# A change to a kernel

A Trainium2 kernel in raw Bass. Each change is traced through the code before it is run; then its result is given, and at the end why.

## The inputs

From the reference program:

~~~python
D_MODEL = 1024
BATCH = 1
SEQ = 128
DEPTH = 1
DEC_BATCH = 1
DEC_SEQ = 512
PAST_LEN = 128
GRID_W = 64
D_CONV = D_MODEL // 2
CONV_GROUPS = 8
CONV_WIDTH = 3
GLA_HEADS = 4
GLA_DV = (D_MODEL - D_CONV) // GLA_HEADS
GLA_DK = GLA_DV // 2
GLA_DK_TOT = GLA_HEADS * GLA_DK
GLA_DV_TOT = GLA_HEADS * GLA_DV
GLA_LOW_RANK = 16
GLA_TAU = 16.0
GLA_CHUNK = 64
N_EXPERTS = 16
EC_CAPACITY_FACTOR = 2
D_EXPERT = 1024
N_MOD = 6
EPS = 1e-6
SPLIT_SIZES = (D_CONV, D_CONV, D_CONV, GLA_DK_TOT, GLA_DK_TOT, GLA_DV_TOT, GLA_DV_TOT, 2 * GLA_LOW_RANK)
P_TOT = 3 * D_CONV + 2 * GLA_DK_TOT + 2 * GLA_DV_TOT + 2 * GLA_LOW_RANK
kernel_name = "hybrid_conv_gla_ec_moe_diffusion_step"
_drawn_inputs = setup_inputs
def setup_inputs(seed: int = 0) -> dict:
    key = jax.random.key(seed)
    ks = jax.random.split(key, 24)
    nrm = lambda k, shape, s: jax.random.normal(k, shape, jnp.float32) * s
    D = D_MODEL
    return {
        "x_prompt": nrm(ks[0], (BATCH, SEQ, D), 1.0),
        "x_sample": nrm(ks[1], (DEC_BATCH, DEC_SEQ, D), 1.0),
        "state_gla_fwd": nrm(ks[2], (DEC_BATCH, DEPTH, GLA_HEADS, GLA_DK, GLA_DV), 0.5),
        "state_gla_bwd": nrm(ks[3], (DEC_BATCH, DEPTH, GLA_HEADS, GLA_DK, GLA_DV), 0.5),
        "c": nrm(ks[4], (DEC_BATCH, D), 1.0),
        "c_ctx": nrm(ks[5], (D,), 1.0),
        "w_mod": nrm(ks[6], (DEPTH, D, N_MOD * D), 0.5 * D ** -0.5),
        "b_mod": nrm(ks[7], (DEPTH, N_MOD * D), 0.02),
        "g_norm1": 1.0 + nrm(ks[8], (DEPTH, D), 0.02),
        "g_norm2": 1.0 + nrm(ks[9], (DEPTH, D), 0.02),
        "w_in": nrm(ks[10], (DEPTH, D, P_TOT), D ** -0.5),
        "w_conv": nrm(ks[11], (DEPTH, CONV_WIDTH, D_CONV), CONV_WIDTH ** -0.5),
        "b_conv": nrm(ks[12], (DEPTH, D_CONV), 0.02),
        "w_a_up_f": nrm(ks[13], (DEPTH, GLA_LOW_RANK, GLA_DK_TOT), GLA_LOW_RANK ** -0.5),
        "b_a_f": 1.0 + nrm(ks[14], (DEPTH, GLA_DK_TOT), 0.5),
        "w_a_up_b": nrm(ks[15], (DEPTH, GLA_LOW_RANK, GLA_DK_TOT), GLA_LOW_RANK ** -0.5),
        "b_a_b": 1.0 + nrm(ks[16], (DEPTH, GLA_DK_TOT), 0.5),
        "g_gla_norm": 1.0 + nrm(ks[17], (DEPTH, GLA_HEADS, GLA_DV), 0.02),
        "w_out": nrm(ks[18], (DEPTH, D, D), D ** -0.5),
        "w_router": nrm(ks[19], (DEPTH, D, N_EXPERTS), D ** -0.5),
        "w_gate": nrm(ks[20], (DEPTH, N_EXPERTS, D, D_EXPERT), D ** -0.5),
        "w_up": nrm(ks[21], (DEPTH, N_EXPERTS, D, D_EXPERT), D ** -0.5),
        "w_down": nrm(ks[22], (DEPTH, N_EXPERTS, D_EXPERT, D), D_EXPERT ** -0.5),
        "g_final": 1.0 + nrm(ks[23], (D,), 0.02),
    }
def setup_inputs(seed=0):
    import zlib
    import numpy as np
    out = dict(_drawn_inputs(seed))
    spreads = {}
    factors = {'state_gla_fwd': 8.0,
     'state_gla_bwd': 8.0,
     'g_norm2': 7.779,
     'b_conv': 8.0,
     'g_gla_norm': 8.0,
     'g_final': 2.898}
    for name, (base, spread) in spreads.items():
        noise = np.random.default_rng([zlib.crc32(name.encode()), seed]).standard_normal(out[name].shape)
        drawn = base * np.exp(spread * noise) if base else spread * noise
        out[name] = __import__('jax').numpy.asarray(drawn.astype(out[name].dtype))
    for name, factor in factors.items():
        out[name] = (out[name] * factor).astype(out[name].dtype)
    return out
~~~

## The kernel

This version passes the check below. Parts that the changes do not touch are left out, as marked.

~~~python
from contextlib import ExitStack
import concourse.bass as bass
from concourse import mybir
F32 = mybir.dt.float32
F32R = mybir.dt.float32r
U32 = mybir.dt.uint32
I32 = mybir.dt.int32
ALU = mybir.AluOpType
ACT = mybir.ActivationFunctionType
AX = mybir.AxisListType
P = 128
D = 1024
KC = D // P
T_LAT, T_CTX = 512, 128
T = T_LAT + T_CTX
NT = T // P
# ... lines 17 to 24 left out
E = 16
CAP_L, CAP_C = 2 * T_LAT // E, 2 * T_CTX // E
SLOTS = CAP_L + CAP_C
# ... lines 28 to 58 left out
W_XR = W_HI + 16384
# ... lines 60 to 77 left out
def first_phase_jobs():
# ... lines 79 to 84 left out
    jobs += ["xb0", "att0", "att1", "mod8", "xb1", "modT8", "rb", "o0", "att2", "rbT", "o1", "xb2", "att3", "oT0"]
    jobs += ["oT1", "o2", "att4", "xb3", "o3", "oT2", "g1_0", "o4", "oT3", "oT4"]
    jobs += ["wo0", "wo1", "x2T0", "x2T1", "lp0", "wo2", "lg0", "lp1", "lg1", "x2T2", "wo3", "lp2", "lg2", "x2T3", "lp3", "lg3", "eR", "pT", "g1_1", "sel", "selg", "wo4", "g2_0", "g2_1",
             "x2T4", "lp4", "lg4", "pTc", "ixTc", "ixT", "pcT"]
    return jobs
KV_PAIRS = [(0, 7), (1, 6), (2, 5), (3, 4), (8, 9)]
JOBS = first_phase_jobs()
# ... lines 92 to 99 stand in the diff
    names += [n for n in JOBS[JOBS.index("modT0b"):JOBS.index("wo0")] if n not in OPENED and n not in LATE]
    return names + LATE + [n for n in JOBS[JOBS.index("wo4") + 1:] if n not in UNCLAIMED]
CLAIMS = claims_in_order()
def place_jobs():
    last = [None] * 4
    at = CLAIMS.index
    def ended(pair):
        name = last[pair]
        return (-1, pair) if name is None else (at(HELD.get(name, name)), at(name) if name not in HELD else len(CLAIMS) + at(name))
    for name in CLAIMS:
        free = [p for p in range(4) if ended(p)[0] < at(name)]
        pair = FORCED[name] if name in FORCED else min(free, key=ended)
        PAIR[name], BEFORE[name] = pair, last[pair]
# ... lines 113 to 115 left out
assert sorted(CLAIMS + UNCLAIMED) == sorted(JOBS)
# ... lines 117 to 131 left out
def last_job(unit):
    if unit in ("mod0", "mod1", "mod2", "mod3"):
        return unit + "b"
    return CHUNK_JOBS[unit][3] if unit in CHUNK_JOBS else "wo4" if unit[:2] == "wo" else unit
# ... lines 136 to 142 left out
def job(name):
    return JOBS.index(name)
def build(nc, x_prompt, x_sample, s_fwd, s_bwd, c, c_ctx, w_mod, b_mod, g_norm1, g_norm2, w_in, w_conv, b_conv,
# ... lines 146 to 148 left out
    with ctx:
        def at(name, offset, shape, dt=F32):
            return nc.alloc_sbuf_tensor_at(name, shape, dt, offset=offset)
        def sem(name):
            return ctx.enter_context(nc.semaphore(name))
# ... lines 154 to 163 left out
        ident = small("ident", [P, P])
# ... lines 165 to 176 left out
        gather_idx = small("gather_idx", [P, E], U32)
# ... lines 178 to 215 left out
        xr = at("xr", W_XR, [P, 2, D])
# ... lines 217 to 239 left out
        y_rows = at("y_rows", B_YL, [SLOTS, D])
# ... lines 241 to 250 left out
        RTK = B_YL
# ... lines 252 to 255 left out
        first_hot = at("first_hot", W_YT + 2560 * 6, [P, NT - 1, CAP_L])
        lower = at("lower", W_YT + 2560 * 7, [P, P])
        places = at("places", W_YT + 2560 * 7 + 512, [P, CAP_L])
        probsT = at("probsT", RTK + 512, [E, T])
        probs_half = at("probs_half", RTK + 512, [48, 2 * P])
        merge = at("merge", RTK + 1536, [E, 4, CAP_L])
# ... lines 262 to 265 left out
        selr = at("selr", RTK + 5120, [E, 5, P])
# ... lines 267 to 270 left out
        hn = nc.dram_tensor("hn", [T, D], F32, kind="Internal").ap()
# ... lines 272 to 275 left out
        pairs = [ctx.enter_context(nc.psum_tensor(f"pair{i}", [P, 2 * 512], F32)) for i in range(4)]
        names = """job_done prm_in tail_in decay_in st_in const_ready mask_ready param_ready silu_ready o_root
# ... lines 278 to 282 left out
            smax_ready probs_ready probsT_ready selr_ready idx_ready wo4_read x2c_ready rootc_ready ctx_scaled xTc_done xT_first state_out fin_state dve_chain act_chain
# ... lines 284 to 287 left out
        (job_done, prm_in, tail_in, decay_in, st_in, const_ready, mask_ready, param_ready, silu_ready, o_root,
# ... lines 289 to 293 left out
         exp_ready, smax_ready, probs_ready, probsT_ready, selr_ready, idx_ready, wo4_read, x2c_ready, rootc_ready, ctx_scaled, xTc_done, xT_first, state_out, fin_state, dve_chain,
# ... lines 295 to 308 left out
        hn_out = [sem(f"hn_out{i}") for i in range(2)]
        read_by = {"prm": [(param_ready, 1)], "prm2": [(param_ready, 2)], "alow": [(alow_ready, 1)], "pT": [(probsT_ready, 1)]}
        for i, u in enumerate(MOD_ORDER):
            read_by[f"mod{u}"] = [(modrow_ready, i + 1)]
            read_by[f"modT{u}"] = [(mod_sum, i + 1)]
        for t in range(NT):
            read_by[f"xT{t}"] = [(hT_low, t + 1), (hT_high, t + 1)]
            read_by[f"v{t}"] = [(v_sb_ready, t + 1)]
            read_by[f"att{t}"] = [(att_double, t + 1), (att_ready, 2 * (t + 1))]
            read_by[f"o{t}"] = [(o_sq, t + 1), (o_norm, t + 1)]
            read_by[f"oT{t}"] = [(yb_ready, t + 1)]
            read_by[f"wo{t}"] = [(wo_read, 2 * t + 2)]
            read_by[f"x2T{t}"] = [(h2_low, t + 1), (h2_high, t + 1)]
            read_by[f"lg{t}"] = [(lg_ready, t + 1)]
        read_by["wo4"] = [(wo4_read, 1), (wo_read, 2 * NT - 1)]
        read_by["eR"] = [(selr_ready, 1)]
        read_by["sel"] = [(idx_ready, 2)]
        read_by["rb"] = [(rb_ready, 1)]
# ... lines 327 to 333 stand in the diff
            read_by[f"la{h}"] = [(abs_ready, h + 1), (min_ready, h + 1)]
            read_by[f"ks{h}"] = [(ksT_ready, h + 1)]
            read_by[f"og{h}"] = [(og_act, h + 1)]
        for j in range(CH):
            read_by[f"xc{j}"] = [(xc_ready, j + 1)]
            read_by[f"xv{j}"] = [(u_ready, j + 1)]
            read_by[f"xb{j}"] = [(ya_ready, j + 1)]
        for i in range(len(KV_PAIRS)):
            read_by[f"kv{i}"] = [(kv_ready, i + 1)]
        for v in range(2):
            read_by[f"g1_{v}"] = [(g1_ready, v + 1)]
            read_by[f"g2_{v}"] = [(g2_ready, v + 1)]
# ... lines 346 to 349 left out
        def tile(t):
            return slice(t * P, (t + 1) * P)
        def tokens_raw(k):
            return raw[k // (KC // 2)][:, k % (KC // 2), :]
        def claim(pe, name):
            if BEFORE[name]:
                for signal, value in read_by[BEFORE[name]]:
                    pe.wait_ge(signal, value)
            return pairs[PAIR[name]]
        def claim_last(pe, pair):
            for signal, value in read_by[LAST_ON[pair]]:
                pe.wait_ge(signal, value)
        def result(eng, name):
            eng.wait_ge(job_done, job(name) + 1)
            return pairs[PAIR[name]]
# ... lines 365 to 368 left out
        gate_ps, up_ps = pairs[0][:, 0:512], pairs[0][:, 512:1024]
        ctx_ps, sc_ps = pairs[1][:, 0:512], pairs[1][:, 512:1024]
        sums_ps = [sc_ps[:, 0:1], pairs[2][:, 0:1]]
        y_ps = [pairs[3][:, 0:512], pairs[3][:, 512:1024]]
# ... lines 373 to 379 left out
        def xT_ps(kk):
            o = kk // 4 * 512 + kk % 4 * SLOTS
            return pairs[2][:, o:o + SLOTS]
        block = ctx.enter_context(nc.Block())
        @block.sync
        def _(sp):
            def load_unit(n):
                name = UNITS[n]
                place, turns = unit_place(name)
                if turns:
                    last = max(i for i in range(n) if PLACES[i] == place)
                    sp.wait_ge(job_done, job(last_job(UNITS[last])) + 1)
# ... lines 392 to 431 left out
            sp.wait_ge(job_done, job("mod11") + 1)
# ... lines 433 to 440 left out
            sp.wait_ge(job_done, job("o4") + 1)
# ... lines 442 to 451 left out
            def load_part(n, j):
                src = (w_gate, w_up)[n % 2][0, n // 6, n % 6 // 2 * 512:n % 6 // 2 * 512 + 512, :]
                sp.wait_ge(sums_out[j], 32)
                sp.wait_ge(job_done, job(f"x2T{j}") + 1)
# ... lines 456 to 468 left out
            for j in range(3):
                load_part(BY_ROWS, j)
            sp.wait_ge(wo_half, NT)
            load_rows(4)
# ... lines 473 to 480 stand in the diff
            load_part(BY_ROWS, 3)
            sp.wait_ge(job_done, job("lg4") + 1)
            sp.wait_ge(sums_ctx, 32)
            load_rows(9)
            for n in range(TURNS, 6 * (E - 1)):
                load_later(n)
            sp.dma_start(gfin[:, :], g_final.partition_broadcast(P)).then_inc(gfin_in, 16)
            for n in range(6 * (E - 1), 6 * E):
                load_later(n)
# ... lines 490 to 503 left out
        def _(pool):
# ... lines 505 to 515 left out
            link(g.memset(ident[:, :], 0.0))
            g.affine_select(out=ident[:, :], in_=ident[:, :], compare_op=ALU.not_equal, fill=1.0, base=0,
# ... lines 518 to 533 left out
            pool.wait_ge(job_done, job("la3") + 1)
# ... lines 535 to 537 left out
            pool.wait_ge(job_done, job("lg2") + 1)
            g.iota(probs_t[:, :, E:E + 1], pattern=[[P, NT], [0, 1]], base=0, channel_multiplier=1,
                   allow_small_or_imprecise_dtypes=True)
            g.iota(places[:, :], pattern=[[1, CAP_L]], base=0, channel_multiplier=0, allow_small_or_imprecise_dtypes=True)
# ... lines 542 to 546 left out
            link(g.tensor_copy(gather_idx[:, :], fill_rows[:, :]))
            g.memset(selr[:, 3:5, :], 0.0).then_inc(pad_ready, 1)
            g.iota(pad_rows[:, :].rearrange("e (b s) -> e b s", s=32), pattern=[[1, 4], [4, 32]], base=4 * (T_CTX - CAP_C) + 4 * CAP_C,
                   channel_multiplier=0, allow_small_or_imprecise_dtypes=True).then_inc(pad_ready, 1)
            pool.wait_ge(idx_ready, 1)
            pool.wait_ge(hn_out[0], 32)
            pool.wait_ge(hn_out[1], 32)
            g.indirect_dma_start(xs[0:CAP_L, 0, :], None, hn[0:T_LAT, :],
                                 bass.IndirectOffsetOnAxis(ap=gather_idx[0:CAP_L, 0:1], axis=0)).then_inc(xs_full[0], 16)
# ... lines 556 to 558 left out
            link(g.tensor_tensor(xr[:, 0, cols], xr[:, 0, cols], gate1b[:, 1, cols], ALU.mult))
            pool.wait_ge(x_in[NT - 1], 32)
            g.tensor_tensor(x_sb[:, NT - 1, cols], x_sb[:, NT - 1, cols], xr[:, 0, cols], ALU.add).then_inc(x2c_ready, 1)
# ... lines 562 to 566 left out
            def gather(e):
# ... lines 568 to 572 left out
                g.indirect_dma_start(xs[:, e % 2, :], None, hn[:, :],
                                     bass.IndirectOffsetOnAxis(ap=gather_idx[:, e:e + 1], axis=0)
                                     ).then_inc(xs_full[e % 2], 16)
            def add_rows(e):
                pool.wait_ge(yl_ready, e + 1)
                pool.wait_ge(yc_ready, e + 1)
                if e:
# ... lines 580 to 589 stand in the diff
            for e in range(E - 1):
                if e + 2 < E:
                    gather(e + 2)
                add_rows(e)
# ... lines 594 to 613 left out
        def _(act):
# ... lines 615 to 635 left out
            def mod_row(u):
                pp = result(act, f"mod{u}")
                i = MOD_ORDER.index(u)
                if i >= 2:
                    act.wait_ge(job_done, job(f"modT{MOD_ORDER[i - 2]}") + 1)
                n = mod_width(u)
                a.activation(mod_rows[:, i % 2, 0:n], pp[:, 0:n], ACT.Copy).then_inc(modrow_ready, 1)
            def square_sum(t):
                a.activation(xr[:, t % 2, :], x_sb[:, t, :], ACT.Square, scale=D ** -0.5, accum_out=rms[:, 0, t:t + 1]
# ... lines 645 to 657 left out
            def tile_low(t):
                pp = result(act, f"xT{t}")
                a.activation(raw[0][:, :, tile(t)], pp[:, 0:512].rearrange("p (k n) -> p k n", n=P), ACT.Copy
                             ).then_inc(hT_low, 1)
            def split_hi(name, j):
# ... lines 663 to 667 left out
                if name[:2] == "wo":
                    act.wait_ge(job_done, job(f"xb{j}" if name == "wo0" else "xb3") + 1)
                elif name == "qk":
                    act.wait_ge(job_done, job("mod2a") + 1)
                else:
                    act.wait_ge(job_done, job(CHUNK_JOBS[CHUNK_UNITS[CHUNK_UNITS.index(name) - 1]][j]) + 1)
# ... lines 674 to 833 left out
            def doubled(t):
                pp = result(act, f"att{t}")
                if t >= 2:
                    act.wait_ge(job_done, job(f"o{t - 2}") + 1)
# ... lines 838 to 856 left out
            def mixed_hi(t):
                act.wait_ge(yb_ready, t + 1)
                act.wait_ge(ya_ready, CH)
                act.wait_ge(job_done, job("att4" if t < 2 else f"wo{t - 2}") + 1)
# ... lines 861 to 883 left out
            def store_rows(t):
                act.wait_ge(xr_ready, NT + t + 1)
                act.dma_start(hn[tile(t), :], xr[:, t % 2, :]).then_inc(hn_out[t % 2], 16)
                act.dma_start(sum_l[tile(t), :], x_sb[:, t, :]).then_inc(sums_out[t], 16)
            def h2_turn(t, half=0):
                pp = result(act, f"x2T{t}")
                if t >= 2:
                    act.wait_ge(job_done, job(f"lg{t - 2}") + 1)
# ... lines 892 to 894 left out
            def router_parts(t):
                act.wait_ge(job_done, job(f"lp{t}") + 1)
                if t >= 2:
                    act.wait_ge(job_done, job(f"lg{t - 2}") + 1)
                a.activation(parts[:, t % 2, :], pairs[PAIR[f"lg{t}"]][:, 0:P], ACT.Copy).then_inc(part_ready, 1)
# ... lines 900 to 916 left out
            gate_row("g1_1", 1, gate1b, g1_ready)
            act.wait_ge(hn_out[0], 32)
            act.wait_ge(job_done, job("x2T2") + 1)
            act.wait_ge(wo_half, NT)
            a.activation(xr[:, 0, 0:512], pairs[PAIR["wo4"]][:, 0:512], ACT.Copy).then_inc(wo4_read, 1)
            def second_gate(v):
                dst, n = ((gate_l, 2), (gate_c, 4))[v]
                pp = result(act, f"g2_{v}")
# ... lines 925 to 929 left out
            def first_tokens():
                for kk in range(KC):
                    act.wait_ge(xTp_done, kk // 4 + 1)
                    ins = a.activation(xT[:, 0, kk, 0:CAP_L], xT_ps(kk)[:, 0:CAP_L], ACT.Identity,
                                       bias=mod[:, 3 * KC + kk, 0:1], scale=scale2[:, kk, 0:1])
                    ins.then_inc(xT_first if kk < KC - 1 else xT_lat, 1)
            def tokens(e, k):
                act.wait_ge(xs_lat, e)
                for kk in range(KC):
                    ins = a.activation(xT[:, k % 2, kk, 0:CAP_L], xT[:, k % 2, kk, 0:CAP_L], ACT.Identity,
                                       bias=mod[:, 3 * KC + kk, 0:1], scale=scale2[:, kk, 0:1])
                ins.then_inc(xT_lat, 1)
# ... lines 942 to 964 left out
            def expert(e, k):
                if 0 < k < E - 1:
                    tokens(e + 1, k + 1)
# ... lines 968 to 974 left out
                if k == 0:
                    tokens(e + 1, k + 1)
# ... lines 977 to 991 left out
            square_sum(NT - 1)
            first_tokens()
            act.wait_ge(smax_ready, 2)
            a.activation(probs[:, NT - 1, :], probs[:, NT - 1, :], ACT.Exp).then_inc(exp_ready, 1)
# ... lines 996 to 1001 stand in the diff
        def _(dve):
            v = nc.vector
            steps = [0]
            def link(ins):
# ... lines 1006 to 1008 left out
            pp = result(dve, "prm")
            v.tensor_copy(param[:, 0:R_ALL], pp[:, 0:R_ALL]).then_inc(param_ready, 1)
            def inverse_after(r, cols, mean, ready=None):
# ... lines 1012 to 1018 left out
                if ready is None:
# ... lines 1020 to 1039 left out
            def normalise(t):
                v.tensor_scalar(xr[:, t % 2, :].rearrange("p (h j q) -> p h j q", h=2, j=4),
                                x_sb[:, t, :].rearrange("p (h q j) -> p h j q", h=2, j=4), rms[:, 5, t:t + 1], None, ALU.mult
                                ).then_inc(xr_ready, 1)
            def modulation(u):
                pp = result(dve, f"modT{u}")
# ... lines 1046 to 1062 left out
            def tile_high(t):
                pp = result(dve, f"xT{t}")
# ... lines 1065 to 1132 left out
            def decay(h):
# ... lines 1134 to 1156 left out
                if h >= 2:
                    dve.wait_ge(job_done, job(f"ks{h - 2}") + 1)
# ... lines 1159 to 1289 left out
            def head_norm(t):
# ... lines 1291 to 1293 left out
                if t >= 2:
                    dve.wait_ge(job_done, job(f"oT{t - 2}") + 1)
# ... lines 1296 to 1351 left out
            dve.wait_ge(job_done, job("oT4") + 1)
# ... lines 1353 to 1361 left out
            def high_chunks(t):
                pp = result(dve, f"x2T{t}")
                if t >= 2:
                    dve.wait_ge(job_done, job(f"lg{t - 2}") + 1)
# ... lines 1366 to 1371 left out
            for t in range(NT - 1):
                pp = pairs[PAIR[f"wo{t}"]]
                dve.wait_ge(x_in[t], 32)
                if t >= 2:
                    dve.wait_ge(hn_out[t % 2], 16 * (t // 2))
                for half in range(2):
                    cols = slice(512 * half, 512 * half + 512)
                    dve.wait_ge(*((wo_half, t + 1) if half == 0 else (job_done, job(f"wo{t}") + 1)))
# ... lines 1380 to 1382 left out
                    v.tensor_tensor(x_sb[:, t, cols], x_sb[:, t, cols], xr[:, t % 2, cols], ALU.add).then_inc(x2_ready, 1)
# ... lines 1384 to 1394 left out
            dve.wait_ge(job_done, job(f"lp{NT - 2}") + 1)
            dve.wait_ge(job_done, job(f"lg{NT - 4}") + 1)
            v.tensor_copy(parts[:, (NT - 2) % 2, :], pairs[PAIR[f"lg{NT - 2}"]][:, 0:P]).then_inc(part_ready, 1)
            router_row(NT - 2)
            def softmax(lo, hi, turn):
# ... lines 1400 to 1405 left out
                dve.wait_ge(exp_ready, turn)
# ... lines 1407 to 1411 left out
            def first_ranks():
                row = result(dve, "eR")[:, 0:T_LAT]
# ... lines 1414 to 1428 left out
                v.tensor_tensor(first_hot[:, :, :], places[:, :].unsqueeze(1).to_broadcast([P, NT - 1, CAP_L]),
                                ranks[:, 2, 0:NT - 1].unsqueeze(2).to_broadcast([P, NT - 1, CAP_L]), ALU.is_equal
                                ).then_inc(selr_ready, 1)
            def turned_probs():
                pp = result(dve, "pT")
                v.tensor_copy(probs_half[:, :], pp[0:48, 0:2 * P]).then_inc(probsT_ready, 1)
                dve.wait_ge(probsT_ready, 1)
            def first_chosen():
                pp = pairs[PAIR["sel"]]
                result(dve, "sel")
                dve.wait_ge(pad_ready, 2)
                v.tensor_copy(gather_idx[0:CAP_L, 0:1], pp[0:CAP_L, 1:2]).then_inc(idx_ready, 1)
                dve.wait_ge(job_done, job("selg") + 1)
                v.tensor_copy(gain[:, 0, 0:1], pp[:, 0:1]).then_inc(idx_ready, 1)
            def ctx_high():
                cols = slice(512, 1024)
                pp = result(dve, "wo4")
                dve.wait_ge(g1_ready, 2)
                dve.wait_ge(hn_out[0], 32)
                dve.wait_ge(x_in[NT - 1], 32)
                v.tensor_tensor(xr[:, 0, cols], pp[:, cols], gate1b[:, 1, cols], ALU.mult).then_inc(wo_read, 1)
                dve.wait_ge(wo_read, 2 * NT - 1)
                v.tensor_tensor(x_sb[:, NT - 1, cols], x_sb[:, NT - 1, cols], xr[:, 0, cols], ALU.add).then_inc(x2c_ready, 1)
            def ctx_parts():
                dve.wait_ge(job_done, job(f"lp{NT - 1}") + 1)
                v.tensor_copy(parts[:, (NT - 1) % 2, :], pairs[PAIR[f"lg{NT - 1}"]][:, 0:P]).then_inc(part_ready, 1)
# ... lines 1455 to 1462 left out
            def ctx_rows():
                c = slice(NT - 1, NT)
                v.tensor_scalar(xr[:, 0, :].rearrange("p (h j q) -> p h j q", h=2, j=4),
                                x_sb[:, NT - 1, :].rearrange("p (h q j) -> p h j q", h=2, j=4), rms[:, 5, c], None, ALU.mult
                                ).then_inc(ctx_scaled, 1)
            def ctx_ranks():
                row = result(dve, "pTc")[:, 512:512 + P]
# ... lines 1470 to 1476 left out
            def ctx_largest():
                pp = result(dve, "pTc")
# ... lines 1479 to 1481 left out
                v.tensor_scalar(selr[:, 4, CAP_L:SLOTS], topi_c[:, 0:CAP_C], float(T_LAT), None, ALU.add
# ... lines 1483 to 1492 left out
            def merge_halves():
                low_v, low_i = topv_l[0:E, 0:CAP_L], topi_l[0:E, 0:CAP_L]
                v.tensor_copy(merge[:, 0, :], topv_l[32:48, CAP_L - 1::-1])
                v.tensor_scalar(merge[:, 1, :], topi_l[32:48, CAP_L - 1::-1], float(T_LAT // 2), None, ALU.add)
                link(v.tensor_copy(merge[:, 2, :], low_i))
                v.tensor_tensor(merge[:, 3, :], low_v, merge[:, 0, :], ALU.is_ge)
                link(v.tensor_tensor(merge[:, 2, :], merge[:, 2, :], merge[:, 1, :], ALU.subtract))
                link(v.tensor_tensor(merge[:, 2, :], merge[:, 2, :], merge[:, 3, :], ALU.mult))
                v.tensor_tensor(selr[:, 4, 0:CAP_L], merge[:, 2, :], merge[:, 1, :], ALU.add).then_inc(selr_ready, 1)
            four = lambda ap: ap.rearrange("e (b s) -> e b s", s=32)
            dve.wait_ge(state_out, 32)
            def rounds(lo, hi):
                largest(probs_half[:, :], CAP_L, topv_l, topi_l, lo, hi)
            def first_ctx_tokens():
                dve.wait_ge(xT_lat, 1)
                dve.wait_ge(xTc_done, 1)
                src = pairs[2][:, :].rearrange("p (b n) -> p b n", b=2)[:, :, 0:4 * SLOTS].rearrange(
                    "p b (k s) -> p b k s", s=SLOTS)[:, :, :, CAP_L:SLOTS]
                dst = xT[:, 0, :, CAP_L:SLOTS].rearrange("p (b k) s -> p b k s", b=2)
                by = lambda ap: ap.rearrange("p (b k) v -> p b k v", b=2).to_broadcast([P, 2, 4, CAP_C])
# ... lines 1513 to 1518 stand in the diff
            turned_probs()
            first_chosen()
            rounds(0, 2)
            ctx_high()
            v.memset(xT[:, 0, :, SLOTS:96], 0.0).then_inc(pads_zero, 1)
            rounds(2, 3)
            high_chunks(NT - 1)
            ctx_parts()
            rounds(3, 4)
            ctx_normal()
            router_row(NT - 1)
            softmax(NT - 1, NT, 2)
# ... lines 1531 to 1542 stand in the diff
                v.tensor_tensor(selr[:, 1, b * CAP_L:(b + 1) * CAP_L], topv_l[0:E, 0:CAP_L], merge[:, 0, :], ALU.max)
            dve.wait_ge(pad_ready, 3)
            link(v.tensor_copy(selr[:, 2, :], pad_rows[:, :]))
            for b in range(4):
# ... lines 1547 to 1556 stand in the diff
                v.tensor_copy(row_l[:, :], pp[:, 0:E])
                v.tensor_copy(row_c[:, :], pp[:, 2 * E:3 * E])
# ... lines 1559 to 1565 stand in the diff
                                      src[32 * s:32 * s + 32, :].rearrange("p (k r c) -> p r k c", k=n, r=4)[:, r, :, :])
                return ins
            def tokens(e, k):
                dve.wait_ge(xs_full[k % 2], 16 * (e // 2 + 1))
                if k >= 2:
                    dve.wait_ge(gu_used, 2 * (e - 1))
                turned(xT[:, k % 2], xs[:, k % 2, :], 0, KC)
                turned(xT[:, k % 2], xs[:, k % 2, :], 1, KC).then_inc(xs_lat, 1)
                turned(xT[:, k % 2], xs[:, k % 2, :], 2, KC).then_inc(xs_turned, 1)
                dve.wait_ge(xs_turned, e)
                dst = xT[:, k % 2, :, CAP_L:SLOTS]
                v.tensor_tensor(dst, dst, scale2[:, :, 1:2].to_broadcast([P, KC, CAP_C]), ALU.mult).then_inc(xT_ctx, 1)
                dve.wait_ge(xT_ctx, 2 * e + 1)
                v.tensor_tensor(dst, dst, mod[:, 3 * KC:4 * KC, 1:2].to_broadcast([P, KC, CAP_C]), ALU.add).then_inc(xT_ctx, 1)
            def scaled(e, kind):
                ps, row, n, parts, first = ((y_ps[0], gate_l, CAP_L, 2, 0), (y_ps[1][:, 0:256], gate_c, CAP_C, 4, CAP_L))[kind]
# ... lines 1582 to 1589 left out
            def expert(e, k):
                if 0 < k < E - 1:
                    tokens(e + 1, k + 1)
# ... lines 1593 to 1601 left out
                v.tensor_tensor(in_fours(act_c[0:64, :]), in_fours(act_c[64:P, :]),
                                ctx_ps[64:P, :].rearrange("p (q j) -> p j q", j=4), ALU.mult).then_inc(act_c_ready, 1)
                dve.wait_ge(act_c_ready, e + 1)
                for s in range(2):
# ... lines 1606 to 1614 stand in the diff
                    finish_third()
                dve.wait_ge(dl_done, e + 1)
                if e:
                    dve.wait_ge(y_added, 16 * e)
# ... lines 1619 to 1651 left out
                v.tensor_scalar(x_sb[:, 3, :], final_gain[:, 2, :], rms[:, 5, 3:4], None, ALU.mult).then_inc(fin_ready, 1)
            def spread(dst_l, dst_c, row):
                for b in range(2):
                    v.tensor_copy(dst_l[64 * b:64 * b + 64, :], row(0)[64 * b:64 * b + 64, 512 * b:512 * b + 512])
# ... lines 1656 to 1662 stand in the diff
                              ident[64 * b:64 * b + 64, 64 * b:64 * b + 64].unsqueeze(1).to_broadcast([64, 2, 64]))
            for b in range(4):
                ins = v.tensor_copy(add_c[32 * b:32 * b + 32, :].rearrange("p (c n) -> p c n", c=4),
                              ident[32 * b:32 * b + 32, 32 * b:32 * b + 32].unsqueeze(1).to_broadcast([32, 4, 32]))
# ... lines 1667 to 1674 left out
        def _(pe):
            mm, turn = nc.tensor.matmul, nc.tensor.transpose
# ... lines 1677 to 1681 left out
            def end(ins, name):
                assert JOBS[done[0]] == name, (JOBS[done[0]], name)
                done[0] += 1
                ins.then_inc(job_done, 1)
            def turn_params():
                pe.wait_ge(prm_in, 160)
                pe.wait_ge(const_ready, 2)
                pp = claim(pe, "prm")
                end(turn(pp[:, 0:R_ALL], param_rows[:, :], ident[0:R_ALL, 0:R_ALL]), "prm")
            def turn_second_params():
                pe.wait_ge(decay_in, 176)
                pp = claim(pe, "prm2")
                for j in range(4):
                    ins = turn(pp[:, 6 * j:6 * j + 6], second_rows[:, j:512:4], ident[0:6, 0:6])
                end(ins, "prm2")
            def mod_products(u):
# ... lines 1698 to 1703 left out
                pp = claim(pe, f"mod{u}")
# ... lines 1705 to 1707 left out
                end(ins, f"mod{u}")
            def mod_turn(u):
                i = MOD_ORDER.index(u)
                pe.wait_ge(modrow_ready, i + 1)
                pp = claim(pe, f"modT{u}")
                for j in range(mod_width(u) // P):
                    cols = slice(j, 512, 4) if u in (6, 7, 8, 9) else tile(j)
                    ins = turn(pp[:, tile(j)], mod_rows[:, i % 2, cols], ident[:, :])
                end(ins, f"modT{u}")
# ... lines 1717 to 1719 left out
            def shift_products():
                pe.wait_ge(mod_ready, 14)
                pe.wait_ge(decay_in, 176)
                pp = claim(pe, "rb")
                for k in range(KC):
                    ins = mm(pp[0:2, 0:E], mod[:, 3 * KC + k, :], w_router_sb[:, k, :], start=k == 0, stop=k == KC - 1)
                end(ins, "rb")
            def shift_spread():
                pe.wait_ge(rb_ready, 1)
                pp = claim(pe, "rbT")
                for i in range(2):
                    ins = mm(pp[:, i * E:(i + 1) * E], ident[0:2, i:i + 1].to_broadcast([2, P]), shifted[:, :],
                             start=True, stop=True)
                end(ins, "rbT")
            def fours(k):
                return slice(512 * (k // 4) + k % 4, 512 * (k // 4) + 512, 4)
            def turn_rows(name, ready, rows, part=tile):
                pe.wait_ge(xr_ready, ready)
                pp = claim(pe, name)
                for k in range(KC):
                    ins = turn(pp[:, tile(k)], rows[:, part(k)], ident[:, :])
                end(ins, name)
            def passes(w_hi_part, w_lo_part, tokens_hi_part, tokens_lo_part):
                return ((w_hi_part, tokens_hi_part), (w_hi_part, tokens_lo_part), (w_lo_part, tokens_hi_part))
            def project(name, unit, j):
                pe.wait_ge(wlo_ready, SPLITS.index((unit, j)) + 1)
                pp = claim(pe, name)
                end(project_rows(pp, unit, j, range(KC)), name)
# ... lines 1748 to 1756 left out
            def low_rank():
                pe.wait_ge(tail_in, 16)
                pp = claim(pe, "alow")
# ... lines 1760 to 1765 left out
                end(ins, "alow")
            def log_decay(h):
                pe.wait_ge(alow_ready, 1)
                pe.wait_ge(decay_in, 176)
                pp = claim(pe, f"la{h}")
# ... lines 1771 to 1911 left out
            def turn_heads(t):
                pe.wait_ge(o_norm, t + 1)
                pp = claim(pe, f"oT{t}")
                for h in range(H):
                    ins = turn(pp[:, tile(h)], norm_r[t % 2][:, tile(h)], ident[:, :])
                end(ins, f"oT{t}")
            def gate_rows(which, chunk, v):
                pp = claim(pe, f"g{which}_{v}")
                for k in range(KC):
                    ins = turn(pp[:, tile(k)], mod[:, chunk + k, v:v + 1].to_broadcast([P, P]), ident[:, :])
                end(ins, f"g{which}_{v}")
# ... lines 1923 to 1948 left out
            project("xb2", "xb", 2)
# ... lines 1950 to 1962 left out
            def output_projection(t, half, rows=range(KC)):
                pe.wait_ge(yTlo_ready, t + 1)
                pe.wait_ge(wlo_ready, SPLITS.index((f"wo{half}", 3)) + 1)
                pp = claim(pe, f"wo{t}") if half == 0 and rows[0] == 0 else pairs[PAIR[f"wo{t}"]]
# ... lines 1967 to 1971 left out
                if rows[-1] == KC - 1:
                    if half == 1:
                        end(ins, f"wo{t}")
                    else:
                        ins.then_inc(wo_half, 1)
            def router(t):
                pe.wait_ge(h2_low, t + 1)
                pe.wait_ge(h2_high, t + 1)
                pp = claim(pe, f"lg{t}")
# ... lines 1981 to 1983 left out
                end(ins, f"lp{t}")
            def router_sum(t):
                pe.wait_ge(part_ready, t + 1)
                pp = pairs[PAIR[f"lg{t}"]]
                end(mm(pp[:, 512:512 + E], parts[:, t % 2, :], group_sum[:, :], start=True, stop=True), f"lg{t}")
# ... lines 1989 to 2015 left out
            def turn_probs():
                pe.wait_ge(probs_ready, 1)
                pp = claim(pe, "pT")
                for t in range(NT - 1):
                    if t < 2:
                        ins = turn(pp[0:E, tile(t)], probs[:, t, :], ident[:, :])
                    else:
                        ins = mm(pp[32:32 + E, tile(t - 2)], probs[:, t, :], ident[:, :], start=True, stop=True)
# ... lines 2024 to 2030 stand in the diff
                turn(pp[:, 512:512 + P], probs[:, NT - 1, 0:1].to_broadcast([P, P]), ident[:, :])
                end(turn(pp[0:E, 0:P], probs[:, NT - 1, :], ident[:, :]), "pTc")
            def choose_first_ctx():
                pe.wait_ge(selr_ready, 2)
                pe.wait_ge(ctx_scaled, 1)
                pe.wait_ge(xT_lat, 1)
                hot = first_hot[:, 0, 0:CAP_C]
                for c in range(KC):
                    ins = mm(xT_ps(c)[:, CAP_L:SLOTS], xr[:, 0, tile(c)], hot, start=True, stop=True)
                ins.then_inc(xTc_done, 1)
                end(mm(claim(pe, "ixTc")[CAP_L:SLOTS, 0:2], hot, probs_t[:, NT - 1, 0:E + 1:E], start=True, stop=True), "ixTc")
            def turn_choice():
                pe.wait_ge(selr_ready, 5)
                pe.wait_ge(xT_ctx, 2)
                pp = pairs[2]
                for q in range(4):
                    ins = turn(pp[:, q * E:(q + 1) * E], selr[:, q, :], ident[0:E, 0:E])
                end(ins, "pcT")
            def first_row():
                pe.wait_ge(probs_ready, 1)
                pp = claim(pe, "eR")
                for t in range(NT - 1):
                    ins = turn(pp[:, tile(t)], probs[:, t, 0:1].to_broadcast([P, P]), ident[:, :])
                end(ins, "eR")
            def choose_first():
                pe.wait_ge(selr_ready, 1)
                pp = claim(pe, "sel")
                for half in range(2):
                    for t in range(NT - 1):
                        ins = mm(pp[CAP_L * half:CAP_L * half + CAP_L, 0:2], first_hot[:, t, :], probs_t[:, t, 0:E + 1:E],
                                 start=t == 0, stop=t == NT - 2)
                    end(ins, ("sel", "selg")[half])
# ... lines 2063 to 2083 left out
            def expert(e, k):
                xt = xT[:, k % 2]
                turns = k == E - 1
                def context_products(half):
                    if half == 0:
                        pe.wait_ge(xT_ctx, 2 * e + 2)
                    for j in range(4):
                        for g in range(4):
                            n, w = g % 2, gate_up[half][g // 2]
                            ins = mm(ctx_ps[32 * g:32 * g + 32, :], xt[:, 4 * half + j, CAP_L:96], w[:, j, n * 512:(n + 1) * 512],
# ... lines 2094 to 2100 left out
                for half in range(2):
                    wg, wu = gate_up[half] = weights(e, k, 2 * half), weights(e, k, 2 * half + 1)
                    for j in range(4):
                        kk = 4 * half + j
                        if k == 0:
                            if kk == 4:
                                choose_first_ctx()
                            pe.wait_ge(*((xT_first, kk + 1) if kk < KC - 1 else (xT_lat, 1)))
# ... lines 2109 to 2114 stand in the diff
                    if half == 1:
                        ins.then_inc(gul_done, 1)
# ... lines 2117 to 2123 stand in the diff
                        context_products(half)
                if k == 0:
                    turn_choice()
                    claim_last(pe, 3)
# ... lines 2128 to 2155 left out
            for kk in range(KC):
                ins = turn(xT_ps(kk)[:, 0:CAP_L], xs[0:CAP_L, 0, tile(kk)], ident[0:CAP_L, 0:CAP_L])
                if kk % 4 == 3:
# ... lines 2159 to 2183 left out
~~~

## The check

Each version is built for the chip and then run in the instruction-level simulator with its race detector on. The run must end, and the outputs must be finite and agree with the reference within bounds. A version can fail by a data race, a semaphore race, a deadlock, NaN or inf, wrong values, a read of memory that it has not written, or a refusal by the build. The simulator fills memory that was never written with NaN and refuses most reads of bytes that still belong to an earlier tile.

## Change 1, to the kernel above

~~~diff
--- before.py
+++ after.py
@@ -92,8 +92,8 @@
 OPENED = ["q0", "q1", "k0"]
 LATE = ["wo0", "oT4", "wo1", "x2T0", "wo2", "x2T1", "lg0", "lg1", "wo3", "x2T2", "lg2", "wo4", "x2T3", "lg3", "eR", "pT", "g1_1", "sel"]
 HELD = {"q0": "modT3b", "q1": "modT3b", "k0": "modT3b", "mod5": "la2", "wo4": "pT"}
-FORCED = {"o0": 1, "att2": 0, "rbT": 3, "o1": 2, "xb2": 3, "att3": 0, "wo3": 1, "x2T2": 0, "lg2": 2, "wo4": 3, "x2T3": 0, "lg3": 1, "eR": 1, "g1_1": 0, "sel": 1, "g2_0": 0, "g2_1": 1, "x2T4": 3, "lg4": 3, "pTc": 3, "ixTc": 3, "ixT": 3}
-UNCLAIMED = [f"lp{t}" for t in range(NT)] + ["selg", "pcT"]
+FORCED = {"o0": 1, "att2": 0, "rbT": 3, "o1": 2, "xb2": 3, "att3": 0, "wo3": 1, "x2T2": 0, "lg2": 2, "wo4": 3, "x2T3": 0, "lg3": 1, "eR": 1, "g1_1": 0, "sel": 1, "g2_0": 0, "g2_1": 1, "x2T4": 3, "lg4": 3, "pTc": 3, "ixTc": 3}
+UNCLAIMED = [f"lp{t}" for t in range(NT)] + ["selg", "ixT", "pcT"]
 PAIR, BEFORE = {}, {}
 def claims_in_order():
     names = JOBS[:JOBS.index("modT0b")] + OPENED
@@ -327,7 +327,6 @@
         read_by["rbT"] = [(rb_ready, 2)]
         read_by["pTc"] = [(probsT_ready, 2), (selr_ready, 2)]
         read_by["ixTc"] = [(idx_ready, 3)]
-        read_by["ixT"] = [(idx_ready, 4)]
         for i, n in enumerate(("q0", "q1", "k0", "k1")):
             read_by[n] = [(qk_first, i + 1), (qk_second, i + 1)]
         for h in range(H):
@@ -473,8 +472,6 @@
             sp.wait_ge(job_done, job("wo4") + 1)
             load_rows(5)
             sp.wait_ge(xs_full[0], 16)
-            sp.wait_ge(ctx_scaled, 1)
-            sp.dma_start(hn[tile(NT - 1), :], xr[:, 0, :]).then_inc(hn_out[0], 16)
             load_rows(6)
             sp.wait_ge(x2c_ready, 2)
             load_rows(7)
@@ -580,10 +577,10 @@
                     pool.wait_ge(y_added, 16 * e)
                 g.indirect_dma_start(sums, bass.IndirectOffsetOnAxis(ap=gather_idx[0:SLOTS, e:e + 1], axis=0), y_rows[:, :], None,
                                      compute_op=ALU.add).then_inc(y_added, 16)
-            pool.wait_ge(idx_ready, 4)
+            pool.wait_ge(idx_ready, 3)
             pool.wait_ge(hn_out[0], 48)
             gather(1)
-            pool.wait_ge(idx_ready, 5)
+            pool.wait_ge(idx_ready, 4)
             for t in range(NT - 1):
                 pool.wait_ge(sums_out[t], 32)
             pool.wait_ge(sums_ctx, 32)
@@ -996,6 +993,8 @@
             act.dma_start(sum_c[0:P, :], x_sb[:, NT - 1, :]).then_inc(sums_ctx, 16)
             act.dma_start(sum_c[P:P + PAD, :], x_sb[0:PAD, NT - 1, :]).then_inc(sums_ctx, 16)
             second_gate(1)
+            act.wait_ge(ctx_scaled, 1)
+            act.dma_start(hn[tile(NT - 1), :], xr[:, 0, :]).then_inc(hn_out[0], 16)
             for e in range(E):
                 expert(e, e)
         @block.vector
@@ -1513,6 +1512,13 @@
                 v.tensor_tensor(dst, src, by(scale2[:, :, 1:2]), ALU.mult).then_inc(xT_ctx, 1)
                 dve.wait_ge(xT_ctx, 1)
                 v.tensor_tensor(dst, dst, by(mod[:, 3 * KC:4 * KC, 1:2]), ALU.add).then_inc(xT_ctx, 1)
+            def all_indices():
+                chosen = result(dve, "ixTc")
+                pp = pairs[PAIR["ixTc"]][:, 512:512 + E]
+                dve.wait_ge(job_done, job("ixT") + 1)
+                v.tensor_copy(gather_idx[0:CAP_L, 1:E], pp[0:CAP_L, 1:E])
+                v.tensor_copy(gather_idx[CAP_L:SLOTS, 0:1], chosen[CAP_L:SLOTS, 1:2])
+                v.tensor_copy(gather_idx[CAP_L:SLOTS, 1:E], pp[CAP_L:SLOTS, 1:E]).then_inc(idx_ready, 1)
             softmax(0, NT - 1, 1)
             normalise(NT - 2)
             first_ranks()
@@ -1531,12 +1537,10 @@
             ctx_rows()
             ctx_ranks()
             ctx_largest()
-            rounds(4, 7)
+            rounds(4, 8)
+            merge_halves()
             first_ctx_tokens()
-            pp = result(dve, "ixTc")
-            v.tensor_copy(gather_idx[CAP_L:SLOTS, 0:1], pp[CAP_L:SLOTS, 1:2]).then_inc(idx_ready, 1)
-            rounds(7, 8)
-            merge_halves()
+            all_indices()
             dve.wait_ge(selr_ready, 4)
             for b in range(2):
                 v.tensor_scalar(selr[:, 0, b * CAP_L:(b + 1) * CAP_L], selr[:, 4, 0:CAP_L], 2.0, float(b), ALU.mult, ALU.add)
@@ -1547,10 +1551,6 @@
                 v.tensor_scalar(selr[:, 2, 32 * b:32 * b + CAP_C], topi_c[:, 0:CAP_C], 4.0, float(b), ALU.mult, ALU.add)
             v.tensor_copy(four(selr[:, 3, :])[:, :, 0:CAP_C],
                           topv_c[:, 0:CAP_C].unsqueeze(1).to_broadcast([E, 4, CAP_C])).then_inc(selr_ready, 1)
-            def all_indices():
-                pp = result(dve, "ixT")
-                v.tensor_copy(gather_idx[0:CAP_L, 1:E], pp[0:CAP_L, 1:E])
-                v.tensor_copy(gather_idx[CAP_L:SLOTS, 1:E], pp[CAP_L:SLOTS, 1:E]).then_inc(idx_ready, 1)
             def choice():
                 pp = pairs[2]
                 dve.wait_ge(job_done, job("pcT") + 1)
@@ -1559,7 +1559,7 @@
                 v.tensor_scalar(left_row_c[:, :], pp[:, 3 * E - 1:3 * E], float(4 * T_LAT), None, ALU.add)
                 v.tensor_copy(gain[:, 0, 1:E], pp[:, E + 1:2 * E])
                 v.tensor_copy(gain[:, 1, :], pp[:, 3 * E:4 * E]).then_inc(idx_ready, 1)
-                dve.wait_ge(idx_ready, 5)
+                dve.wait_ge(idx_ready, 4)
             def turned(dst, src, s, n):
                 for r in range(4):
                     ins = v.transpose(dst[32 * r:32 * r + 32, :, 32 * s:32 * s + 32],
@@ -1606,9 +1606,9 @@
                     ins = turned(aTc, act_c, s, 4)
                 ins.then_inc(aTc_ready, 1)
                 if k == 0:
+                    tokens(e + 1, k + 1)
                     choice()
                     dve.wait_ge(g2_ready, 2)
-                    tokens(e + 1, k + 1)
                 if k == E - 1:
                     dve.wait_ge(froot_ready, 1)
                     inverse_after(rms, slice(0, 3), rms[:, 0, 0:3], finv_ready)
@@ -1656,7 +1656,6 @@
                 for b in range(4):
                     ins = v.tensor_copy(dst_c[32 * b:32 * b + 32, :], row(1)[32 * b:32 * b + 32, 256 * b:256 * b + 256])
                 return ins
-            all_indices()
             dve.wait_ge(hn_out[0], 48)
             for b in range(2):
                 v.tensor_copy(add_l[64 * b:64 * b + 64, :].rearrange("p (c n) -> p c n", c=2),
@@ -2024,7 +2023,7 @@
                 end(ins, "pT")
             def turn_indices():
                 pe.wait_ge(selr_ready, 4)
-                end(turn(claim(pe, "ixT")[:, 0:E], selr[:, 4, :], ident[0:E, 0:E]), "ixT")
+                end(turn(pairs[PAIR["ixTc"]][:, 512:512 + E], selr[:, 4, :], ident[0:E, 0:E]), "ixT")
             def ctx_probs():
                 pe.wait_ge(probs_ready, 2)
                 pp = claim(pe, "pTc")
@@ -2109,6 +2108,8 @@
                         for ps, w in ((gate_ps, wg), (up_ps, wu)):
                             if k == 0 and kk == 2 and w is wu:
                                 ctx_probs()
+                            if k == 0 and kk == KC - 1 and w is wu:
+                                turn_indices()
                             for n in range(2):
                                 ins = mm(ps[64 * n:64 * n + 64, :], xt[:, kk, 0:CAP_L], w[:, j, n * 512:(n + 1) * 512],
                                          start=kk == 0, stop=kk == KC - 1)
@@ -2117,7 +2118,6 @@
                     if turns:
                         context_products(half)
                 if k == 0:
-                    turn_indices()
                     claim_last(pe, 1)
                 if not turns:
                     for half in range(2):
~~~

### Trace

1. The hunks in order.
   - `FORCED`/`UNCLAIMED`: `ixT` stops being a claim.
   - `read_by["ixT"]` goes.
   - sync: the wait on `ctx_scaled` and the store of `xr[:, 0, :]` to `hn` rows 512-639 go.
   - pool: the `idx_ready` thresholds 4 and 5 become 3 and 4.
   - scalar: gains that wait and that store, on `hn_out[0]`, after `second_gate(1)`.
   - vector: `all_indices` now makes all three index copies with one increment and runs after `first_ctx_tokens`. `rounds(4, 8)` and `merge_halves` move ahead of `first_ctx_tokens`. `choice` waits for 4. `tokens(1, 1)` goes ahead of `choice` and of the wait on `g2_ready`. The late `all_indices()` call goes.
   - tensor: `turn_indices` writes pair 3 columns 512-527 and is issued at kk = 7 before the up products, not after the loop.

2. Claims. Does the bookkeeping still assert? `claims_in_order` drops names in `UNCLAIMED`, so `CLAIMS + UNCLAIMED` still holds each job once. `JOBS` ends `pTc, ixTc, ixT, pcT`. The PE issues `ctx_probs` at kk = 2, `choose_first_ctx` at kk = 4, `turn_indices` at kk = 7, and `turn_choice` after the loop. That order meets the assertion in `end`. `turn_indices` fires once, since `w is wu` holds once in the inner loop at kk = 7.

3. `idx_ready` counts. `first_chosen` gives 1 and 2, `all_indices` gives 3, `choice` gives 4. Pool waits 1, then 3 before `gather(1)`, then 4. `choice` waits 4. `read_by["ixTc"]` is 3. All printed increments come from the vector queue, so no second producer can meet a threshold early. Lines 568-572 and 2128-2155 are left out; no stale threshold is visible.

4. Pair 3, written now without a claim. What sat in columns 512-527? `pTc` put its row in 512-639, and `ctx_ranks` reads that. `claim(pe, "ixTc")` at kk = 4 waits for `read_by["pTc"] = [(probsT_ready, 2), (selr_ready, 2)]`, earlier on the same PE queue, so that reader is finished. `ixTc` writes columns 0-1 of the first 2 KiB bank; `ixT` writes the second bank. The vector engine reads both only after `result(dve, "ixTc")` and `job("ixT") + 1`. The Trainium skill's PSUM page makes a collision a matter of the same bank and quadrant; by then the PE is on pair 0 or on pair 2. Before `y_ps` reuses pair 3, `claim_last(pe, 3)` waits for the last claim's readers, now `ixTc`, value 3. That increment sits on the last of three copies on the vector queue, a strict FIFO, so it covers both banks.

5. Does the transpose disturb the open gate and up sums? They lie in the two banks of pair 0, while the transpose clears bits in pair 3's second bank only. The PSUM page confines a clear to the bank written, so the sums survive.

6. Operand of `ixT`: `selr[:, 4, :]`, 16 partitions by 128. Columns 0-63 come from `merge_halves`, 64-79 from `ctx_largest`, 80-127 from Pool's memset, which `first_chosen` waited for with `pad_ready` 2. `selr_ready` runs 1 `first_ranks`, then 2 and 3 in `ctx_ranks` and `ctx_largest` (partly left out), then 4 in `merge_halves`. The PE waits for 4. All 128 columns are written before the read.

7. Is there a cycle between vector and PE? Vector: `ctx_ranks`, `ctx_largest`, `rounds(4, 8)`, `merge_halves` (4), then `first_ctx_tokens`, which needs `xTc_done`. The PE gives `xTc_done` at kk = 4 with `selr_ready` 2 and `xT_lat` 1. At kk = 7 it needs `selr_ready` 4, posted before the vector queue blocks. Then `all_indices` sees `ixTc` and `ixT` and posts 3; the vector queue goes on to `selr_ready` 5, and `turn_choice` passes with `xT_ctx` 2. The chain runs one way.

8. Is there a cycle through the scalar queue? Its new wait needs `ctx_rows`, preceded by `softmax(NT - 1, NT, 2)`, which needs `exp_ready` 2. The scalar queue issues that Exp before `second_gate(1)`. `g2_1` comes before `x2T4` in `JOBS`, hence before the experts. The vector queue's `hn_out[0]` wait for 48 and Pool's follow the store; scalar's `expert(0)` comes after the store is issued, so nothing the store needs lies behind it.

9. The store itself. `xr[:, 0, :]` is complete at `ctx_scaled`. `hn_out[0]` counts 16 and 32 for tiles 0 and 2, then 48; scalar has already waited for 32, so no DMA of that semaphore is unfinished when the third starts. Rows 512-639 are disjoint from the first gather's `hn[0:T_LAT, :]`, and `gather(1)` waits for 48.

10. The removed sync wait. Could `load_rows(6)` have leaned on `ctx_scaled`? Its destination is left out. The remaining waits up to load 9 are `xs_full[0]` 16 before 6, `x2c_ready` 2 before 7, `sums_out[3]` 32 and `x2T3` in `load_part(BY_ROWS, 3)`, and `lg4` with `sums_ctx` before 9. `ctx_scaled` comes after the context rows were finished, so it would already have implied `x2c_ready` 2; the explicit wait that stands before 7 suggests the loads carry their own conditions. The old store was not awaited before `load_rows(6)` either, so 6 cannot lie over `xr` slot 0. Other bytes cannot be settled from the lines.

11. `tokens(1, 1)` ahead of `choice`. It waits for `xs_full[1]` 16 from `gather(1)`, which needs `idx_ready` 3 and `hn_out[0]` 48, both earlier than `choice`; Pool blocks on 4 only after issuing that gather. So `choice` can follow without a cycle. It adds to `xT_ctx` from 2 upward: the multiply posts 3, the wait is 2·1 + 1 = 3, the add posts 4. Does losing the earlier waits expose `xT[:, 1]`? The vector queue has already taken `act_c`, whose context products the PE issues after `turn_choice`, and whose scalar part follows `second_gate(1)`. Both removed orderings are thus implied. `choice` and the `g2_ready` wait still precede the visible later users.

12. Values. Rows 0-63, column 0 come from `first_chosen`; rows 0-63 columns 1-15 and rows 64-79 columns 1-15 from `ixT`; rows 64-79 column 0 from `ixTc`. Rows 80-127 keep Pool's fill, linked before. PSUM to `U32` copies run on the vector engine, which may read PSUM. `merge_halves` follows `rounds(4, 8)`, so all eight rounds feed it.

13. Weighing. Every printed count and bank closes. The riskiest new access is the unclaimed write to pair 3's second bank, closed by `claim(pe, "ixTc")` before it and by `idx_ready` 3 after it. What remains is the hidden target of `load_rows(6)`. The forecast is that the version passes.

Verdict before the run: it passes the check (chance of passing: 82 in 100).

### Result

The version failed with a data race.

~~~text
RaceCondition: Single-core race (core 0)
WRITE(ring9_135) without proper synchronization with prior op READ(x_sb_49) which is DVE instruction #402, but this WRITE is only synchronized with DVE instructions through #398. The current op is SDMA packets on HWDGE queue of SP (qSPDynamicHW) engines 0,1,2,3,4,5,6,7,8,9,10,11,12,13,14,15 (#65 on engine 0).
Prior Instruction I-2294 : DVE TensorScalarPtr out=[dt.float32@xr_110_set:[[2048, 128], [1, 1024]]] in=[dt.float32@x_sb_49_set+4096:[[5120, 128], [512, 2], [1, 4], [4, 128]], dt.float32@rms_58_set+29:[[30, 128], [1, 1]]] op0=AluOpType.mult reverse0=False op1=AluOpType.bypass reverse1=False apply_transpose=False is_tensor_scalar_addr=False is_scalar_tensor_tensor=False is_tensor_tensor_scan=False negate_second_output=False  update:S[ctx_scaled]++1
Current Instruction I-282 :  SP DMACopy wait:S[sums_ctx]>=32 out=[dt.float32@ring9_135_set:[[4096, 128], [1, 4096]]] in=[dt.float32@in_w_up_set+1572864:[[4096, 128], [1, 4096]]] queue=qSPDynamicHW mode=Copy oob_is_err=True cce_op=AluOpType.bypass single_packet=False ant_dge_precooked=True  update:S[w_full9]+=16
~~~

## Trying a fix

The current op is the sync queue's `load_rows(9)`, waiting on `sums_ctx` 32; it writes `ring9` over bytes that DVE #402 reads. That reader is `ctx_rows`: `x_sb` at offset 4096 of 5120, tile 4, incrementing `ctx_scaled`. `sums_ctx` covers only scalar's two stores from that tile, and the load is ordered only through DVE #398. The removed `sp.wait_ge(ctx_scaled, 1)` before `load_rows(6)` had ordered every later sync load; step 10 looked only at 6. The repair must order `ctx_rows` before load 9. Waiting for `hn_out[0]` 48 does so, since scalar's store follows `ctx_scaled`. It also covers that store's read of `xr`, which left the sync queue, so a later sync load likely loses any same-ring order behind it.

~~~diff
--- before.py
+++ after.py
@@ -479,4 +479,5 @@
             sp.wait_ge(job_done, job("lg4") + 1)
             sp.wait_ge(sums_ctx, 32)
+            sp.wait_ge(hn_out[0], 48)
             load_rows(9)
             for n in range(TURNS, 6 * (E - 1)):
~~~

The 48 arrives only after the store that waited on `ctx_scaled`, so load 9 and all later sync loads follow `ctx_rows`. Loads 6 and 7 stay early, and the message names neither. The new wait could close a cycle, but the store needs only `second_gate(1)` and `ctx_rows`, neither of which visibly needs load 9. The count is exact: 16, 32, 48. A second fault around the moved vector work may still be hidden. Chance of passing: 80 in 100.

The patched version passed the check.

The run confirms that the missing order before load 9 was the fault and that no second fault trips the check; it was not run on a chip. The patch cures the race but adds more order than the reported race needs: load 9 now awaits the store's completion. A wait for `ctx_scaled` 1 at the same line would order the read alone. The `xr` motive guesses at left-out lines. "step 10 looked only at 6" is false: step 10 also listed the waits before 7 and 9. "the store needs only `second_gate(1)` and `ctx_rows`" is false too: all earlier work on the scalar queue, such as `first_tokens()`, stands before it.

## Why change 1 failed

A wait on an issuing queue orders every DMA issued after it on that queue, and moving the wait takes that order away where no remaining wait implies it. Before the change the sync queue's wait on `ctx_scaled`, whose increment sits on the reading instruction itself, protected the tile from the later refill.

The values on a chip can be wrong too: the Trainium skill's architecture page calls unsynced concurrent access to the same memory a real hazard. Expert weights could land before the context rows are scaled.

The trace in hindsight. Step 10 went wrong. It asked "Could `load_rows(6)` have leaned on `ctx_scaled`?" and listed "`lg4` with `sums_ctx` before 9" as if those were complete, taking the explicit wait before 7 as a sign that the loads carry their own conditions.

The printed code pointed at load 9. `sums_ctx` is posted by the stores that read `x_sb[:, NT - 1, :]`, so a load that waits for it very likely overwrites that tile. `ctx_rows` reads the same tile, and `ctx_scaled` marks its end. Step 10's remark that `ctx_scaled` implies `x2c_ready` 2 runs the wrong way: the remaining waits would have to imply `ctx_scaled`, and they do not.

Step 13 kept load 6 alone as a residue, so its forecast had no ground for load 9. The riskiest place was this removed wait, rather than pair 3's second bank; the patched version passes with that write unchanged.

Three smaller statements were also unsound, though none made this race. Step 10 infers from the store not being awaited that load 6 cannot lie over `xr` slot 0; within one ring a later packet's write comes after an earlier packet's read, so the missing wait alone does not show it. Step 4 says that by then the PE is on pair 0 or pair 2; it can also be on pair 1, where `ctx_ps` lies, which is still not pair 3. Step 11 says that the PE issues the context products after `turn_choice`; for expert 0 it issues them before, so the use of `act_c` does not imply the order that `choice` gave by its wait for `pcT`. Whether the early `tokens(1, 1)` needs that order rests on left-out lines; the patched version passes without it.

To carry over. When a wait leaves a queue, check every later DMA on that queue against it: list the earlier accesses that conflict with the bytes it reads or writes, and find an order that remains for each one.
